# A change to a kernel

A Trainium2 kernel in Tile. Each change is traced through the code before it is run; then its result is given, and at the end why.

## The inputs

From the reference program:

~~~python
D_MODEL = 1024
BATCH = 1
SEQ = 256
DEPTH = 2
D_MIX = D_MODEL
CONV_CH = D_MIX // 2
SGU_CH = D_MIX - CONV_CH
CONV_GROUPS = 8
SGU_HEADS = 4
SGU_HEAD_DIM = SGU_CH // SGU_HEADS
CONV_WIDTH = 31
CHUNK = 128
D_IN = 2 * CONV_CH + 2 * SGU_CH
D_FF = 2816
N_EXPERTS = 8
TOP_K = 2
N_DENSE = (DEPTH + 1) // 2
N_MOE = DEPTH // 2
EPS = 1e-6
DEPTH_2 = 1
N_META = 16
BLOCK = 128
PAD = BLOCK - N_META
HEAD_DIM = 64
SB_HEADS = 8
SB_WIDTH = SB_HEADS * HEAD_DIM
SWA_Q_HEADS = 16
SWA_KV_HEADS = 2
SWA_GROUP = SWA_Q_HEADS // SWA_KV_HEADS
SWA_WIDTH = SWA_Q_HEADS * HEAD_DIM
SWA_KV_WIDTH = SWA_KV_HEADS * HEAD_DIM
WINDOW = 128
ROPE_THETA = 10000.0
RMS_EPS = 1e-6
SPLITS = (SB_WIDTH, SB_WIDTH, SB_WIDTH, SWA_WIDTH, SWA_KV_WIDTH, SWA_KV_WIDTH, SB_WIDTH, SWA_WIDTH, D_MODEL, D_MODEL)
IN_COLS = sum(SPLITS)
_drawn_inputs = setup_inputs
def setup_inputs(seed=0):
    out = dict(first_inputs(seed))
    for name, value in second_inputs(seed + 1).items():
        if name != "x":
            out[name + "_2"] = value
    return out
def setup_inputs(seed=0):
    import zlib
    import numpy as np
    out = dict(_drawn_inputs(seed))
    spreads = {}
    factors = {'conv_nb': 3.478,
     'sgu_nb': 3.863,
     'norm_gain_2': 7.977,
     'attn_sinks_2': 8.0,
     'final_norm_gain_2': 2.707}
    for name, (base, spread) in spreads.items():
        noise = np.random.default_rng([zlib.crc32(name.encode()), seed]).standard_normal(out[name].shape)
        drawn = base * np.exp(spread * noise) if base else spread * noise
        out[name] = __import__('jax').numpy.asarray(drawn.astype(out[name].dtype))
    for name, factor in factors.items():
        out[name] = (out[name] * factor).astype(out[name].dtype)
    return out
~~~

## The kernel

This version passes the check below. Parts that the changes do not touch are left out, as marked.

~~~python
from collections import deque
from contextlib import ExitStack
import numpy as np
import concourse.bass as bass
import concourse.tile as tile
from concourse import mybir
F32 = mybir.dt.float32
F32R = mybir.dt.float32r
I32 = mybir.dt.int32
AF = mybir.ActivationFunctionType
ALU = mybir.AluOpType
AX = mybir.AxisListType
PSUM = bass.MemoryType.PSUM
P = 128
D = 1024
S = 256
KD = 8
CW = 31
FF = 2816
NE = 8
NFT = FF // P
NCH = FF // 256
# ... lines 23 to 41 left out
HD = 64
NM = 16
NK = NM + S
# ... lines 45 to 48 left out
def consts_c():
# ... lines 50 to 54 left out
    half = HD // 2
# ... lines 56 to 60 left out
    t2 = np.arange(S - NM, S)[None, :] + NM
# ... lines 62 to 132 left out
class Stream:
# ... lines 134 to 137 left out
        self.raw, self.parts, self.live = {}, {}, []
        self.cut, self.late, self.lent = cut, set(), []
    def add(self, pool, nraw, nhl, late=False):
        raws = [(pool.tile([P, 2048], F32, tag="raw%d" % i, name="raw"),) for i in range(nraw)]
        hls = [[pool.tile([P, 1024], F32R, tag="w%s%d" % (t, i), name="w" + t) for t in ("hi", "lo")]
               for i in range(nhl)]
        self.raw_free.extend(raws)
        self.hl_free.extend(hls)
        if late:
            self.late.update(id(t) for t in raws + hls)
# ... lines 148 to 185 left out
    def split(self, u):
        nc = self.nc
        while self.ns < min(u, 2 * len(self.plan)):
            r, h = divmod(self.ns, 2)
            hl = self.early(r, self.hl_free) or self.slot(self.hl_free, r >= self.cut)
            if hl is None:
                return
            if r >= self.nf:
                self.fetch(1)
            t = self.raw[r]
            src = t[h] if len(t) == 2 else t[0][:, h * 1024:h * 1024 + 1024]
            nc.scalar.activation(hl[0], src, AF.Copy)
            pool = self.plan[r][1]
            (nc.gpsimd if pool is True or pool and pool[h] else nc.vector).tensor_sub(hl[1], src, hl[0].bitcast(F32))
            if h:
                self.raw.pop(r)
                self.raw_free.append(t)
            self.parts[self.ns] = hl
            self.ns += 1
    def ahead(self, n):
        self.split(self.pos + n)
        self.fetch()
    def release(self, n=None):
        n = len(self.live) if n is None else n
        self.hl_free.extend(self.live[:n])
        self.live = self.live[n:]
# ... lines 212 to 222 left out
class K:
    RAW, HL = (2, 5), (4, 2)
    def __init__(self, nc, tc, I, O, stop=None):
        self.nc, self.tc, self.I, self.O, self.stop = nc, tc, I, O, stop
# ... lines 227 to 230 left out
    def t1(self, name, dt=F32):
        return self.sm.tile([P, S], dt, tag="t1", name=name, bufs=10)
    def rstd(self, ssq, n, add=0.0):
# ... lines 234 to 236 left out
        nc.vector.tensor_scalar(v, ssq, add, EPS, op0=ALU.add, op1=ALU.add)
# ... lines 238 to 250 left out
    def square(self, b, n):
        if n == 0:
            self.xn[b] = (self.sm.tile([P, D], F32, tag="xn", name="xn", bufs=2),
                          self.sm.tile([P, 2], F32, tag="ss", name="ss", bufs=2))
        xn, ss = self.xn[b]
        c = slice(n * 512, n * 512 + 512)
        self.nc.scalar.activation(xn[:, c], self.x[:, b, c], AF.Square, scale=1.0 / 32, accum_out=ss[:, n:n + 1])
    def norm_r(self, b):
        ss = self.xn[b][1]
        return self.rstd(ss[:, 0:1], 1, ss[:, 1:2])
    def norm_xn(self, b, grow, r=None):
        nc = self.nc
        xn = self.xn[b][0]
        r = self.norm_r(b) if r is None else r
        for h in range(2):
            c = slice(h * 512, h * 512 + 512)
            g = grow[h] if isinstance(grow, list) else grow[:, c]
            nc.vector.scalar_tensor_tensor(xn[:, c], self.x[:, b, c], r, g, op0=ALU.mult, op1=ALU.mult)
        return xn
    def transpose_split(self, xn, hH, hL, off, tag="tr", then=None):
        nc = self.nc
        for q in range(2):
# ... lines 273 to 275 left out
            pv = p.rearrange("p (k t) -> p k t", k=4)
            dst = (slice(None), slice(q * 4, q * 4 + 4), slice(off, off + P))
            nc.scalar.activation(hH[dst], pv, AF.Copy)
            nc.vector.tensor_sub(hL[dst], pv, hH[dst].bitcast(F32))
            if then:
                then(q)
    def split_small(self, src, hi, lo):
        nc = self.nc
        nc.scalar.activation(hi, src, AF.Copy)
        nc.vector.tensor_sub(lo, src, hi.bitcast(F32))
    def mm3(self, out, lh, rh, start, stop):
        mm = self.nc.tensor.matmul
        (a, b), (c, d) = lh, rh
        mm(out, a, c, start=start, stop=False)
        mm(out, a, d, start=False, stop=False)
        mm(out, b, c, start=False, stop=stop)
# ... lines 292 to 294 left out
    def plan(self):
        I = self.I
# ... lines 297 to 299 left out
        if self.stop != "CX":
            p += mix(0)
            p.append(gu(0))
            for i in range(NCH):
                p.append(gu(2 * i + 1))
                if i + 1 < NCH:
                    p.append(gu(2 * i + 2))
                p.append((I["w_d"][i], False))
            p += mix(1)
        self.plan_a = list(p)
        if self.stop in ("M0", "F0", "A"):
            return p
        if self.stop != "CX":
            N = NE * NCH
            for c in range(N + 1):
                if c < N:
                    p += [(I["w_moe"][c * 3 + q], c + q == 0 and (False, True)) for q in range(2)]
                if c:
                    p.append((I["w_moe"][(c - 1) * 3 + 2], False))
        if self.stop != "B":
            p += [(I["w_c"][i], i == 1 or 17 <= i < 24 or (False, i == 0)) for i in range(35)]
        return p
    def run(self):
        nc, tc = self.nc, self.tc
        with ExitStack() as es:
# ... lines 325 to 327 left out
            self.cs = en(tc.tile_pool(name="cs", bufs=1))
            self.sm = en(tc.tile_pool(name="sm", bufs=1))
            ring = en(tc.tile_pool(name="ring", bufs=1))
            self.ph = en(tc.tile_pool(name="ph", bufs=1, side="right"))
            self.x = self.cs.tile([P, 2, D], F32, tag="x", name="x")
            self.con = self.cs.tile([P, C_BD], F32, tag="con", name="con")
            self.ident = self.con[:, C_ID:C_ID + P]
            self.cp = self.cs.tile([P, 2 * CP_L + 64 + KD], F32, tag="cp", name="cp")
# ... lines 336 to 341 left out
            self.W.add(ring, self.RAW[0], self.HL[0], True)
            nc.sync.dma_start(self.x[:, 0, :], self.I["x"][:, 0, :])
            if self.stop != "CX":
                g0 = self.sm.tile([1, D], F32, tag="row", name="g0", bufs=2)
# ... lines 346 to 351 left out
            if self.stop != "CX":
                with tc.tile_pool(name="ringx", bufs=1) as ringx:
                    self.W.add(ringx, self.RAW[1], self.HL[1])
                    with tc.tile_pool(name="pa", bufs=1) as self.pa:
                        self.phase_a()
                    if self.stop in ("M0", "F0", "A"):
                        return self.dump()
                    with tc.tile_pool(name="pb", bufs=1) as self.pb:
                        self.phase_b()
                    if self.stop == "B":
                        return self.dump()
                    self.W.drop()
            else:
                self.c_loads()
                self.c_g2()
                self.c_meta()
# ... lines 368 to 374 stand in the diff
        for b in range(2):
            self.nc.sync.dma_start(self.O["out"][0, b * P:(b + 1) * P, :], self.x[:, b, :])
    def phase_a(self):
        nc, I = self.nc, self.I
        self.W.fetch(1)
        nc.sync.dma_start(self.cp, I["cp"])
# ... lines 381 to 397 left out
    def warm(self, n, tag="tr"):
        p = self.pt(tag, "warm")
        for _ in range(n):
# ... lines 401 to 403 left out
    def new_h(self):
        return [self.ph.tile([P, KD, S], F32R, tag="hx%d" % i, name="h") for i in (2, 3)]
    def pump(self, n=1000, until=None):
        while n > 0 and (until is None or self.bg[until]):
# ... lines 408 to 410 left out
            for q in act[:n]:
                q.pop(0)()
            n -= len(act[:n])
    def spread(self, g):
        ps = [self.pt("acc", "row") for _ in range(2)]
# ... lines 416 to 419 left out
    def sgu_const(self, l):
        nc, I = self.nc, self.I
# ... lines 422 to 426 left out
        self.wsT.append(w)
        self.sg2.append(sb)
# ... lines 429 to 432 left out
    def router_gain(self):
        r0 = 2 * CP_L
        self.gr = self.cp[:, r0:r0 + KD * NE].rearrange("p (k e) -> p k e", k=KD)
        self.nc.vector.tensor_mul(self.gr, self.gr, self.cp[:, r0 + KD * NE:r0 + KD * NE + KD]
                                  .unsqueeze(2).to_broadcast([P, KD, NE]))
    def sgu_const2(self, l):
# ... lines 439 to 442 left out
        for h in range(4):
            c = l * CP_L + CP_SNB + h
            nc.vector.scalar_tensor_tensor(sb[:, h, :], p[:, h * P:(h + 1) * P], self.cp[:, c:c + 1],
                                           sb[:, h, :], op0=ALU.mult, op1=ALU.add)
    def mixer(self, l, late=None):
        nc, W, pa, cp = self.nc, self.W, self.pa, self.cp
        base = l * CP_L
        self.hH, self.hL = h = self.new_h()
        yH = pa.tile([P, KD, S], F32R, tag="yH", name="yH")
        yL = pa.tile([P, KD, S], F32R, tag="yL", name="yL")
# ... lines 453 to 455 left out
        pv = [self.pt("mm"), None]
        def vproj(b, ks=range(8)):
            for k in ks:
                self.mm3(pv[b], [t[:, k, b * P:(b + 1) * P] for t in h], ws[k], k == 0, k == 7)
        if l == 0:
            W.split(2)
# ... lines 462 to 464 left out
            ws = W.next(4, ahead=0)
            ws += W.next(4, ahead=0, keep=True)
            vproj(0, range(4))
            W.ahead(1)
            self.transpose_split(self.xns[1], *h, P)
            vproj(0, range(4, 8))
            W.ahead(2)
        else:
            self.transpose_split(self.xns[0], *h, 0)
            self.square(1, 1)
            r1 = self.norm_r(1)
            ws = W.next(4, ahead=0)
            self.xns[1] = self.norm_xn(1, self.grow, r1)
            ws += W.next(4, ahead=0, keep=True)
            vproj(0, range(4))
            self.transpose_split(self.xns[1], *h, P)
            W.ahead(1)
            vproj(0, range(4, 8))
            W.ahead(2)
# ... lines 484 to 486 left out
        st = self.sm.tile([P, 2, 4, 6], F32, tag="st", name="st")
        mv = self.sm.tile([P, 2, 4, 2], F32, tag="mv", name="mv")
        nm = self.sm.tile([P, 8], F32, tag="nm", name="nm")
        def vstat(b):
            nc.scalar.activation(v[:, b, :], pv[b], AF.Gelu)
# ... lines 492 to 496 left out
        pc = [self.pt("acc", "pc") for _ in range(4)]
# ... lines 498 to 524 left out
        pv[1] = self.pt("tr")
# ... lines 526 to 557 left out
            self.lend(NE * NCH, self.ph.tile([P, 2048], F32, tag="hx3", name="raw"))
            self.lend(NCH + 2, self.ph.tile([P, 2048], F32, tag="hx2", name="raw"))
# ... lines 560 to 569 left out
        def g_out(hp):
# ... lines 571 to 580 left out
            hi, lo = yH[:, 4 + 2 * hp:6 + 2 * hp, :], yL[:, 4 + 2 * hp:6 + 2 * hp, :]
# ... lines 582 to 601 left out
        wo(0, wb, 6, ns=(0,))
# ... lines 603 to 608 left out
        wo(0, wb, 6, ns=(1,))
# ... lines 610 to 637 left out
        wo(0, wd, 2, ks=(0,))
# ... lines 639 to 642 left out
        wo(1, wc, 0, ns=(0,))
# ... lines 644 to 647 left out
        wo(1, wc, 0, ns=(1,))
        W.release(2)
        W.ahead(2 if l else 1)
        wo(1, wd, 2, ks=(0,))
# ... lines 652 to 665 left out
    def t2(self, name, dt=F32):
        return self.sm.tile([P, 512], dt, tag="t2", name=name, bufs=2)
# ... lines 668 to 679 left out
    def gln1(self, pc, l, j, full=True):
# ... lines 681 to 693 left out
        pc, sq = g
# ... lines 695 to 700 left out
        pc = g[0]
# ... lines 702 to 707 left out
        pc, cs = g
        self.nc.scalar.activation(cs, pc[:, :S], AF.Copy)
        self.nc.vector.tensor_mul(cs, pc[:, S:], cs)
    def gln5b(self, g, l, j, yH):
# ... lines 712 to 714 left out
        pc = g[0][:, S:]
        nc.scalar.activation(pc, cs, AF.Silu, scale=cp[:, g0:g0 + 1], bias=cp[:, b0:b0 + 1])
        nc.scalar.activation(yH[:, j, :], pc, AF.Copy)
    def gln6(self, g, j, yH, yL):
        self.nc.vector.tensor_sub(yL[:, j, :], g[0][:, S:], yH[:, j, :].bitcast(F32))
    def preload(self, func):
        self.nc.scalar.preload_act_table(func)
    def ffn(self):
        nc, W = self.nc, self.W
# ... lines 724 to 728 left out
        r1 = self.norm_r(1)
        w = [W.next(8, ahead=1), None]
        self.xns[1] = self.norm_xn(1, self.grow, r1)
        w[1] = W.next(8, ahead=0, keep=True)
        av = []
        for b in range(2):
            p = self.pt("mm")
            for f in range(2):
                for k in range(8):
                    self.mm3(p[:, f * S:(f + 1) * S], [t[:, k, b * P:(b + 1) * P] for t in h], w[f][k], k == 0, k == 7)
                    if (b, f, k) == (0, 1, 3):
                        self.transpose_split(self.xns[1], *h, P, "acc")
                        W.ahead(2)
            pv = p.rearrange("p (f g c) -> p f g c", f=2, g=2)
            a = self.t1("a")
            v = a.rearrange("p (f c) -> p f c", f=2)
            nc.scalar.activation(v, pv[:, :, 0, :], AF.Silu)
            nc.vector.tensor_mul(v, v, pv[:, :, 1, :])
            av.append(a)
        acc = [[self.pt("acc") for _ in range(2)] for _ in range(2)]
        def gu(f, mid=None):
# ... lines 750 to 755 left out
            s = self.t2("s")[:, :S]
# ... lines 757 to 759 left out
            self.split_small(s, *act[f])
        def down(f, b, w, n):
            c = slice(n * 512, n * 512 + 512)
            self.mm3(acc[b][n], [t[:, b * P:(b + 1) * P] for t in act[f]], [t[:, c] for t in w[f % 2]],
                     f == 0, f == NFT - 1)
        def turn():
            for f in range(2):
                act[f] = (self.t1("aH", F32R), self.t1("aL", F32R))
                p = self.pt("tr")
                for b in range(2):
                    nc.tensor.transpose(p[:, b * P:(b + 1) * P], av[b][:, f * P:(f + 1) * P], self.ident)
                self.split_small(p[:, :S], *act[f])
        gu(2, turn)
# ... lines 773 to 791 left out
        wg = W.next(8, ahead=2, keep=True)
# ... lines 793 to 795 left out
        s = self.t2("s")[:, :S]
# ... lines 797 to 799 left out
        self.split_small(s, *act[f])
        W.hl_free.extend(W.live[2:4])
        del W.live[2:4]
        w2 = W.next(2, ahead=2, keep=True)
# ... lines 804 to 815 left out
    def phase_b(self):
# ... lines 817 to 821 left out
        N = NE * NCH
        act, aT, y = {}, {}, {}
        comb = []
        for c in range(N + 1):
            e, i = divmod(c, NCH)
            if c < N:
                p = self.pt("mm", "gu")
                self.gate_up(p, e, 0)
            if c == 0:
                for q in (2, 3):
                    self.gather(0, q)
                rest()
                self.onehot_t(0)
# ... lines 835 to 841 stand in the diff
            if comb:
                comb.pop(0)()
            if 0 < c <= N:
                e1, i1 = divmod(c - 1, NCH)
# ... lines 846 to 858 stand in the diff
            if c < N and e % 2 == 1 and e + 1 < NE:
                if i == 4:
                    self.onehot(e // 2 + 1)
                elif 5 <= i <= 8:
                    self.gather(e // 2 + 1, i - 5)
                elif i == 9:
# ... lines 865 to 867 left out
            if c == N - 4:
                self.tc.mark_branch_hint_location("most", engines=[getattr(mybir.EngineType, e) for e in ("PE", "DVE", "Activation", "Pool", "SP")])
            if c == N - 3:
                self.overflow()
            if self.stop != "B":
                if c == 60:
                    self.c_loads()
                elif c == 64:
                    self.c_g2()
                elif c == 66:
                    self.c_rows()
                elif c == 68:
# ... lines 880 to 888 stand in the diff
        nc, pb = self.nc, self.pb
        V, A, mm = nc.vector, nc.scalar, nc.tensor.matmul
        lend = self.lend
        lend(NCH, *[pb.tile([P, D], F32, tag="yy", name="raw", bufs=2) for _ in range(2)])
        self.xnH = pb.tile([P, 2, D], F32R, tag="xnH", name="xnH")
        hf = pb.tile([P, KD, S], F32, tag="hx1", name="hf")
        self.xnL = pb.tile([P, 2, D], F32R, tag="xnL", name="xnL")
        sm = lambda n, name: pb.tile([P, n], F32, tag=name, name=name)
        be = lambda t: t.rearrange("p (b e) -> p b e", b=2)
        lg, ps = self.pt("mm", "lg"), self.pt("mm", "pos")[:, 0:16]
        cmp, rk, sel, self.posm = self.t1("cmp")[:, :128], sm(16, "rk"), sm(16, "sel"), sm(16, "posm")
        tri = self.con[:, C_TRI:C_TRI + P]
        half = lambda b: slice(b * NE, (b + 1) * NE)
        def turn(b, engs):
            for q in range(2):
                p = self.pt("acc", "ht")
                for k in range(4):
                    c = (q * 4 + k) * P
                    nc.tensor.transpose(p[:, k * P:(k + 1) * P], self.x[:, b, c:c + P], self.ident)
                d = hf[:, q * 4:q * 4 + 4, b * P:(b + 1) * P]
                pv = p.rearrange("p (k t) -> p k t", k=4)
                if engs[q] is V:
                    V.tensor_copy(d, pv)
                else:
                    A.activation(d, pv, AF.Copy)
        def logits(b):
            for k in range(KD):
                mm(lg[:, half(b)], hf[:, k, b * P:(b + 1) * P], self.gr[:, k, :], start=(k == 0), stop=(k == KD - 1))
        def split_hi(b):
            A.activation(self.xnH[:, b, :], xn[b], AF.Copy)
# ... lines 919 to 921 left out
        turn(0, (A, V))
        turn(1, (A, A))
# ... lines 924 to 929 left out
        lend(60, *[self.sm.tile([P, D], F32, tag="row", name="raw", bufs=2) for _ in range(2)])
# ... lines 931 to 933 left out
        for b in range(2):
            V.tensor_scalar(rk[:, half(b)], lg[:, half(b)], r[b], None, op0=ALU.mult)
# ... lines 936 to 940 left out
        V.tensor_reduce(sel, cmp.rearrange("p (e f) -> p e f", f=NE), axis=AX.X, op=ALU.add)
        V.tensor_scalar(sel, sel, 1.5, None, op0=ALU.is_lt)
        mm(ps, tri, sel, start=True, stop=False)
        mm(ps[:, half(1)], self.ones, sel[:, half(0)], start=False, stop=True)
        self.warm(10, "acc")
        split_lo(1)
        lend(60, *[self.sm.tile([P, D], F32, tag="xn", name="raw", bufs=2) for _ in range(2)])
        V.scalar_tensor_tensor(self.posm, sel, -FAR, ps, op0=ALU.mult, op1=ALU.add)
        self.onehot(0)
        self.W.release()
        self.W.ahead(4)
        def rest():
            ex, m1 = sm(16, "ex"), sm(3, "m1")
# ... lines 954 to 956 left out
            A.activation(ex, ex, AF.Exp)
            self.preload(AF.Silu)
            pc = self.pt("acc", "count")
            mm(pc[:, 0:NE], self.ones, sel[:, half(0)], start=True, stop=False)
            mm(pc[:, 0:NE], self.ones, sel[:, half(1)], start=False, stop=True)
            V.tensor_mul(ex, ex, sel)
            V.tensor_reduce(m1, be(ex), axis=AX.X, op=ALU.add)
            V.reciprocal(m1, m1)
            self.gate = sm(16, "gate")
            V.tensor_mul(be(self.gate), be(ex), m1.unsqueeze(2).to_broadcast([P, 2, NE]))
            V.tensor_reduce(cm, pc[:, 0:NE], axis=AX.X, op=ALU.max)
            self.cnt = pb.tile([P, 1], I32, tag="cnt", name="cnt")
            V.tensor_copy(self.cnt, cm)
        return rest
    def onehot(self, pr):
        oh = self.pb.tile([P, 2, 2, P], F32R, tag="oh", name="oh", bufs=2)
# ... lines 973 to 976 left out
    def onehot_t(self, pr):
        nc = self.nc
        oh = self.pairs[pr][0]
        ohT = self.sm.tile([P, 4, P], F32R, tag="t2", name="ohT", bufs=2)
# ... lines 981 to 985 left out
        nc.scalar.activation(ohT, p.rearrange("p (i t) -> p i t", i=4), AF.Copy)
        self.pairs[pr][1] = ohT
    def new_hx(self, pr):
        return [(self.ph if e % 3 == 2 else self.pb).tile([P, 2, KD, P], F32R, tag="hx%d" % (e % 3), name="hx")
                for e in (2 * pr, 2 * pr + 1)]
    def gather(self, pr, q):
        nc = self.nc
        oh, _, hx = self.pairs[pr]
# ... lines 994 to 1000 left out
        pv = p.rearrange("p (k e s) -> p e k s", k=2, e=2)
        hi, lo = [[hx[j][:, i, 2 * q:2 * q + 2, :] for j in range(2)] for i in range(2)]
        for j in range(2):
            nc.scalar.activation(hi[j], pv[:, j], AF.Copy)
        for j in range(2):
            nc.vector.tensor_sub(lo[j], pv[:, j], hi[j].bitcast(F32))
    def gate_up(self, p, e, half, ahead=4):
        w = self.W.next(4, ahead=ahead)
        hx = self.pairs[e // 2][2][e % 2]
        for k in range(4):
            kk = half * 4 + k
            self.mm3(p, [hx[:, t, kk, :] for t in range(2)], w[k], kk == 0, kk == 7)
# ... lines 1013 to 1017 left out
    def act_t(self, a):
# ... lines 1019 to 1023 left out
        self.split_small(p[:, :S], *r)
# ... lines 1025 to 1029 left out
    def y_split(self, y):
        ys = [self.pb.tile([P, D], F32R, tag="yy", name=t, bufs=2) for t in ("yH", "yL")]
        for n in range(2):
            c = slice(n * 512, n * 512 + 512)
            self.split_small(y[n], ys[0][:, c], ys[1][:, c])
        return ys
    def combine(self, e, b, ys, ns=(0, 1)):
        nc = self.nc
        lhs = self.pairs[e // 2][1][:, 2 * b + e % 2, :]
        for n in ns:
            c = slice(n * 512, n * 512 + 512)
            p = self.pt("acc", "cb")
            nc.tensor.matmul(p, lhs, ys[0][:, c], start=True, stop=False)
            nc.tensor.matmul(p, lhs, ys[1][:, c], start=False, stop=True)
            xs = self.x[:, b, c]
            g = b * NE + e
            nc.vector.scalar_tensor_tensor(xs, p, self.gate[:, g:g + 1], xs, op0=ALU.mult, op1=ALU.add)
    def overflow(self):
        nc, tc, pb = self.nc, self.tc, self.pb
        mm = nc.tensor.matmul
        oh, ohT = [self.t1(n).rearrange("p (b t) -> p b t", b=2) for n in ("ov_oh", "ov_ohT")]
        h = pb.tile([P, KD, P], F32, tag="yy", name="ov_h", bufs=2)
        y = pb.tile([P, D], F32, tag="yy", name="ov_y", bufs=2)
        pm = pb.tile([P, 2], F32, tag="ov_pm", name="ov_pm")
        w = pb.tile([P, 2048], F32, tag="hx0", name="ov_w")
# ... lines 1055 to 1058 left out
        with tc.If(self.most > P, label="most"):
            for e in range(NE):
                nc.vector.memset(y, 0.0)
                for b in range(2):
                    c = b * NE + e
                    nc.vector.tensor_scalar(pm[:, b:b + 1], self.posm[:, c:c + 1], -float(P), None, op0=ALU.add)
# ... lines 1065 to 1068 left out
                for d in range(KD):
# ... lines 1070 to 1074 left out
                with tc.For_i(0, NCH, 1) as i:
# ... lines 1076 to 1088 left out
                    for m in range(2):
                        c = slice(m * 512, m * 512 + 512)
# ... lines 1091 to 1093 left out
                for b in range(2):
                    for m in range(2):
                        c = slice(m * 512, m * 512 + 512)
# ... lines 1097 to 1099 left out
                        nc.vector.scalar_tensor_tensor(xs, p, self.gate[:, g:g + 1], xs, op0=ALU.mult, op1=ALU.add)
    def c_loads(self):
        nc, cs, sm, I = self.nc, self.cs, self.sm, self.I
        mt = self.mt = sm.tile([P, D], F32, tag="xn", name="mt", bufs=2)
# ... lines 1104 to 1107 left out
    def c_row(self, p0):
        t = self.sm.tile([P, D], F32, tag="row", name="row", bufs=2)
        for h in range(2):
            c = slice(h * 512, h * 512 + 512)
            p = self.pt("tr", "row")
            self.nc.tensor.matmul(p, self.ones[p0:p0 + 1, :], self.mt[p0:p0 + 1, c], start=True, stop=True)
            self.nc.scalar.activation(t[:, c], p, AF.Copy)
        return t
    def c_g2(self):
        self.g2 = self.c_row(32)
    def c_meta(self):
        nc, cs, sm = self.nc, self.cs, self.sm
        m = self.meta
        xn = sm.tile([NM, D], F32, tag="xn", name="mx", bufs=2)
        ss = sm.tile([P, 2], F32, tag="ss", name="ms", bufs=2)
        nc.vector.memset(ss, 0.0)
        nc.scalar.activation(xn, m, AF.Square, scale=1.0 / 32, accum_out=ss[0:NM, 0:1])
        r = self.rstd(ss[:, 0:1], 1)[0:NM, :]
        nc.vector.scalar_tensor_tensor(m, m, r, self.g2[0:NM, :], op0=ALU.mult, op1=ALU.mult)
    def c_meta2(self):
        nc, m = self.nc, self.meta
# ... lines 1129 to 1156 stand in the diff
                c = (q * 4 + k) * P
                nc.tensor.transpose(p[:, k * P:(k + 1) * P], u[b][:, c:c + P], self.ident)
            pv = p.rearrange("p (k t) -> p k t", k=4)
# ... lines 1160 to 1204 stand in the diff
        R = pc.tile([1, NK], F32, tag="R", name="R")
        p = self.pt("tr", "rp")
        for b in range(2):
            mm(p[0:1, b * P:(b + 1) * P], self.r2[:, b:b + 1], self.ident, start=True, stop=True)
        V.memset(R[:, 0:NM], 1.0)
        V.tensor_copy(R[:, NM:], p[0:1, 0:S])
        self.cR = R
    def c_column2(self):
        nc, pc = self.nc, self.pc
        V, mm = nc.vector, nc.tensor.matmul
# ... lines 1215 to 1218 left out
        mm(p[0:32, 2:3], R[:, NK - 32:], one, start=True, stop=True)
        mm(p[32:48, 2:3], R[:, NK - NM:], one, start=True, stop=True)
        self.rv = pc.tile([P, 3], F32, tag="rv", name="rv")
        V.tensor_copy(self.rv[:, 0:2], p[:, 0:2])
        V.tensor_copy(self.rv[0:48, 2:3], p[0:48, 2:3])
    def phase_c(self):
        nc, pc, W, I = self.nc, self.pc, self.W, self.I
        V, A, mm = nc.vector, nc.scalar, nc.tensor.matmul
# ... lines 1227 to 1234 stand in the diff
        nc.sync.dma_start(self.cc, I["consts_c"][:, :D_NT2])
        self.sink = pc.tile([P, 16], F32, tag="sink", name="sink")
        src = I["sinks"]
        nc.sync.dma_start(self.sink, bass.AP(tensor=src.tensor, offset=src.offset, ap=[[0, P], [1, 16]]))
        hx = [t[:, :, NM:] for t in hT]
        ws = []
        pv = [self.pt("acc", "pv") for _ in range(3)]
        def v_part(t, ks):
            h = [[u[:, k, t * P:t * P + P] for u in hU] for k in range(KD)]
            for k in ks:
                for j in range(2):
# ... lines 1246 to 1265 stand in the diff
                c = (q * 4 + k) * P
                nc.tensor.transpose(p[:, k * P:(k + 1) * P], self.c_u[b][:, c:c + P], self.ident)
# ... lines 1268 to 1280 stand in the diff
        v01 = self.sm.tile([P, 2, 512], F32, tag="xn", name="v01", bufs=2)
        k3 = self.sm.tile([P, 3, NK], F32R, tag="xn", name="k3", bufs=2)
        ks = [[k3[:, 0, :], k3[:, 1, :]], [k3[:, 2, :], pc.tile([P, NK], F32R, tag="k4", name="k4")]]
        self.rep16 = self.t1("rep16")[0:48, 0:P]
        for r in (slice(0, 32), slice(32, 48)):
            nc.vector.tensor_copy(self.rep16[r].rearrange("p (h c) -> p h c", h=8),
                                  self.ident[r, r.stop - NM:r.stop].unsqueeze(1).to_broadcast([r.stop - r.start, 8, NM]))
        vl = self.t2("vl")
        def v_out():
            self.c_column2()
            rv = self.rv
# ... lines 1292 to 1301 stand in the diff
            self.proj(p[:, :n], w, h, 8, 0, P)
            return p
        self.iR = pc.tile([P, P], F32R, tag="iR", name="iR")
        A.activation(self.iR, self.ident, AF.Copy)
        self.nR = pc.tile([P, 816], F32R, tag="nR", name="nR")
        nc.gpsimd.tensor_copy(self.nR, neg[:, :816])
        self.triR = pc.tile([P, P], F32R, tag="triR", name="triR")
        A.activation(self.triR, neg[:, 816:944], AF.Copy)
        oneR = pc.tile([P, 1], F32R, tag="oneR", name="oneR")
        A.activation(oneR, self.ones[:, 0:1], AF.Copy)
        self.oneR = oneR.to_broadcast([P, P])
        for j in range(4):
            p = proj1(hT, NK)
            a, b = 2 * j, 2 * j + 1
            A.activation(kz[0:64, a, :], p[0:64, 0:S], AF.Copy)
            V.tensor_copy(kz[64:P, b, :], p[64:P, 0:S])
            V.tensor_copy(kp[0:64, j, a * NM:(a + 1) * NM], p[0:64, S:NK])
            V.tensor_copy(kp[64:P, j, b * NM:(b + 1) * NM], p[64:P, S:NK])
            if j == 0:
                v_out()
        q = pc.tile([P, 4, S], F32, tag="o4", name="q", bufs=4)
# ... lines 1323 to 1328 stand in the diff
        o = [pc.tile([P, 4, S], F32, tag="o4", name="o", bufs=4) for _ in range(3)]
        gs = [self.ph.tile([P, KD, S], F32, tag="hx2", name="gs")]
        gs += [self.sm.tile([P, 4, S], F32, tag="row", name="gw", bufs=2) for _ in range(2)]
        part = lambda g: slice(64 * g, 64 * g + 64)
        def f_k(j):
            p = proj1(hT, NK)
            turn = self.rope(p, NK, 0, 1.0)
            def rest():
                kr = turn()
                def place():
                    for g in range(2):
                        A.activation(ks[g][0][part(g)], kr[part(g)], AF.Copy)
                    for g in range(2):
                        r, o = part(g), part(1 - g)
                        hi, lo = ks[g]
                        nc.gpsimd.tensor_sub(lo[r], kr[r], hi[r].bitcast(F32))
                        for t in ks[g]:
# ... lines 1346 to 1348 left out
        def f_v(j):
            p = proj1(hT, NK)
            A.activation(vsT, p[:, :NK], AF.Copy)
            self.sw_rep(vsT)
        def f_q(j):
            p = proj1(hx, S)
            turn = self.rope(p, S, NM, 0.125)
            def rest():
                qr = turn()
                def place():
                    for g in range(2):
                        r, o = part(g), part(1 - g)
                        t = qs[j // 4][:, j % 4, g, :]
                        A.activation(t[r], qr[r], AF.Copy)
# ... lines 1363 to 1365 left out
        def f_c(dst):
            p = proj1(hx, S)
            A.activation(dst, p[:, :S], AF.Copy)
# ... lines 1369 to 1375 left out
        def F():
            late.append(next(fill)())
            later = [f() for f in late[:-1] if f]
            late[:-1] = [f for f in later if callable(f)]
        self.sb_setup1(kp, q, v01, vl)
        self.sb1(0, kz, q)
        F()
        self.sb_setup2()
        self.sb1(1, kz, q)
        F()
        for i in range(8):
            self.sb2(i)
            if i == 7:
                self.sw1(0, qs, ks)
# ... lines 1390 to 1392 left out
            if i < 6:
                self.sb1(i + 2, kz, q)
# ... lines 1395 to 1398 left out
        def silu(i):
            A.activation(z[i], z[i], AF.Silu)
        def oz(i):
            os.append([pc.tile([P, 4, S], F32R, tag="z4", name="oH", bufs=3),
                       pc.tile([P, 4, S], F32R, tag="o4", name="oL", bufs=4)])
            self.split_small(o[i], *os[i])
        def sigm(dp):
            gb = gs[0][:, 2 * dp:2 * dp + 2, :]
            gw = gs[1 + dp // 2][:, 2 * (dp % 2):2 * (dp % 2) + 2, :]
            for g in (gb, gw):
                A.activation(g, g, AF.Sigmoid)
            return gb, gw
        pt0 = pc.tile([P, 2, 8, P], F32, tag="m8", name="pt0", bufs=2)
        self.sw["pt0"] = pt0
        for j in range(8):
# ... lines 1414 to 1419 left out
            if j < 7:
                self.sw1(j + 1, qs, ks)
# ... lines 1422 to 1441 left out
        mH, mL = [pool.tile([P, KD, S], F32R, tag=t, name="mg", bufs=n) for pool, t, n in ((pc, "m8", 2), (self.ph, "hx3", 1))]
        acc = [[self.pt("acc") for _ in range(2)] for _ in range(2)]
        def wo(w, k, ns=(0, 1), bs=(0, 1)):
            for b in bs:
                for n in ns:
# ... lines 1447 to 1476 left out
        half = [slice(h * 512, h * 512 + 512) for h in range(2)]
# ... lines 1478 to 1481 left out
        def root(b):
            ss = self.xn[b][1]
# ... lines 1484 to 1486 left out
        def scale(b, h, rs):
# ... lines 1488 to 1497 left out
        r1 = root(1)
# ... lines 1499 to 1503 left out
        nc, pc, cc = self.nc, self.pc, self.cc
        mm = nc.tensor.matmul
# ... lines 1506 to 1526 left out
        return self.pc.tile([P, 400], F32, tag="lb", name=name, bufs=6)
# ... lines 1528 to 1530 left out
        nc.scalar.activation(l, l, AF.Exp, scale=-1.0)
# ... lines 1532 to 1534 left out
    def sb1(self, h, kz, q):
        nc = self.nc
        mm = nc.tensor.matmul
# ... lines 1538 to 1544 left out
        hl = [self.pc.tile([P, 400], F32R, tag=t, name=t, bufs=2) for t in ("sH", "sL")]
# ... lines 1546 to 1550 left out
        mm = nc.tensor.matmul
# ... lines 1552 to 1564 left out
        mm = nc.tensor.matmul
# ... lines 1566 to 1575 left out
    def rope(self, p, n, pos0, scale):
# ... lines 1577 to 1580 left out
        def turn():
            cos, sin = cc[:, D_COS + pos0:D_COS + pos0 + n], cc[:, D_SIN + pos0:D_SIN + pos0 + n]
            for d in range(4):
                a, b = slice(32 * d, 32 * d + 32), slice(32 * (d ^ 1), 32 * (d ^ 1) + 32)
                nc.gpsimd.tensor_mul(rt[a, :n], qt[b, :n], sin[b])
            nc.gpsimd.tensor_mul(qt[:, :n], qt[:, :n], cos)
            nc.gpsimd.tensor_add(qt[:, :n], qt[:, :n], rt[:, :n])
            return qt[:, :n]
# ... lines 1589 to 1594 left out
        nc, pc, cc = self.nc, self.pc, self.cc
# ... lines 1596 to 1610 left out
        nc, pc = self.nc, self.pc
        mm = nc.tensor.matmul
# ... lines 1613 to 1652 left out
        mm = nc.tensor.matmul
# ... lines 1654 to 1666 left out
        mm = nc.tensor.matmul
# ... lines 1668 to 1688 left out
        mm = nc.tensor.matmul
# ... lines 1690 to 1698 left out
def kernel(**inputs):
# ... lines 1700 to 1703 left out
    I = {k: nc.dram_tensor(k, v.shape, mybir.dt.from_np(v.dtype), kind="ExternalInput").ap() for k, v in arrays.items()}
# ... lines 1705 to 1709 left out
~~~

## The check

Each version is built for the chip and then run in the instruction-level simulator with its race detector on. The run must end, and the outputs must be finite and agree with the reference within bounds. A version can fail by a data race, a semaphore race, a deadlock, NaN or inf, wrong values, a read of memory that it has not written, or a refusal by the build. The simulator fills memory that was never written with NaN and refuses most reads of bytes that still belong to an earlier tile. Tile gives a tile its slot at its first write; tiles of one tag take their slots in the order in which the code first writes them, while other ready work may be reordered; a deadlock over slots is found when the kernel is built.

## Change 1, to the kernel above

~~~diff
--- before.py
+++ after.py
@@ -368,7 +368,8 @@
                 self.c_rows()
                 self.c_meta2()
                 with tc.tile_pool(name="pj", bufs=1) as pj:
-                    self.c_enter([lambda ns: 0] * 2)
+                    self.c_ready()
+                    self.c_enter(0, None)
             with tc.tile_pool(name="pc", bufs=1) as self.pc:
                 self.phase_c()
     def dump(self):
@@ -835,7 +836,7 @@
             if 0 < c < N:
                 aT[c - 1] = self.act_t(act.pop(c - 1))
             if c < N:
-                self.gate_up(p, e, 1, 2 if c == N - 1 else 4)
+                self.gate_up(p, e, 1)
                 act[c] = self.silu_mul(p)
             if c == N - 1 and self.stop != "B":
                 nc.scalar.preload_act_table_set("natural_log_exp_and_others")
@@ -846,13 +847,16 @@
                 if i1 == 0:
                     y[e1] = [self.pt("acc", "y") for _ in range(2)]
                 w = self.W.next(2, ahead=4 if c < N - 1 else 2)
-                if c == N and self.stop != "B":
-                    self.c_ready()
                 for n in range(2):
                     self.down(y[e1], aT[c - 1], i1, w, n)
                     if c == N - 1 and n == 0:
                         aT[c] = self.act_t(act.pop(c))
-                        self.W.ahead(4)
+                        if self.stop != "B":
+                            self.c_ready()
+                            self.W.ahead(4)
+                if c == N and self.stop != "B":
+                    self.c_enter(e1, y.pop(e1))
+                    return
                 if i1 == NCH - 1:
                     ys = self.y_split(y.pop(e1))
                     comb = [lambda b=b, e1=e1, ys=ys, **kw: self.combine(e1, b, ys, **kw) for b in range(2)]
@@ -880,9 +884,6 @@
                     self.c_meta()
                 elif c == 70:
                     self.c_meta2()
-        if self.stop != "B":
-            self.c_enter(comb)
-            return
         for f in comb:
             f()
     def routing(self):
@@ -1129,28 +1130,38 @@
         p = self.pt("tr", "mp")
         for k in range(KD):
             nc.tensor.transpose(p[:, k * NM:(k + 1) * NM], m[:, k * P:(k + 1) * P], self.ident[0:NM, 0:NM])
-        self.hT = [self.ph.tile([P, KD, NK], F32R, tag="hx2", name="hT")]
-        p = p[:, 0:P].rearrange("p (k t) -> p k t", k=KD)
-        h = self.hT[0]
-        self.split_small(p, h[:, :, 0:NM], h[:, :, NM:2 * NM])
+        h = self.ph.tile([P, KD, NK], F32R, tag="hx2", name="hT")
+        self.hT = [h]
+        self.split_small(p[:, 0:P].rearrange("p (k t) -> p k t", k=KD), h[:, :, 0:NM], h[:, :, NM:2 * NM])
         nc.vector.tensor_mul(self.g2, self.g2, self.gf)
     def c_rows(self):
         self.gf = self.c_row(64)
     def c_ready(self):
-        nc = self.nc
-        self.hT.append(self.ph.tile([P, KD, NK], F32R, tag="hx3", name="hT"))
-        nc.vector.tensor_copy(self.hT[1][:, :, 0:NM], self.hT[0][:, :, NM:2 * NM].bitcast(F32))
+        h = self.ph.tile([P, KD, NK], F32R, tag="hx3", name="hT")
+        self.nc.gpsimd.tensor_copy(h[:, :, 0:NM], self.hT[0][:, :, NM:2 * NM].bitcast(F32))
+        self.hT.append(h)
         self.gg = [self.pt("mm", "gg") for _ in range(2)]
         for n in range(2):
-            nc.scalar.activation(self.gg[n], self.g2[:, n * 512:n * 512 + 512], AF.Copy)
-    def c_enter(self, before):
+            self.nc.vector.tensor_copy(self.gg[n], self.g2[:, n * 512:n * 512 + 512])
+    def c_enter(self, e, y):
         nc, sm = self.nc, self.sm
         V, A = nc.vector, nc.scalar
         u = [sm.tile([P, D], F32, tag="xn", name="xn", bufs=2) for _ in range(2)]
         half = [slice(h * 512, h * 512 + 512) for h in range(2)]
+        ss = self.css = sm.tile([P, 4, 2], F32, tag="ss4", name="ss4", bufs=2)
+        junk = self.t2("junk")
+        if y:
+            ys = [self.pb.tile([P, D], F32R, tag="yy", name=t, bufs=2) for t in ("yH", "yL")]
+        def split(n):
+            if y:
+                self.split_small(y[n], *[t[:, half[n]] for t in ys])
         def add(b, n):
-            before[b](ns=(n,))
+            if y:
+                self.combine(e, b, ys, (n,))
             V.tensor_mul(u[b][:, half[n]], self.x[:, b, half[n]], self.gg[n])
+        def power(b, n, x=None):
+            A.activation(junk, self.x[:, b, half[n]] if x is None else x, AF.Square, scale=1.0 / 32,
+                         accum_out=ss[:, n + (0 if x is None else 2), b:b + 1])
         def turn(b, q):
             p = self.pt("tr")
             for k in range(4):
@@ -1160,45 +1171,33 @@
             dst = (slice(None), slice(q * 4, q * 4 + 4), slice(NM + b * P, NM + (b + 1) * P))
             A.activation(self.hT[0][dst], pv, AF.Copy)
             return lambda: V.tensor_sub(self.hT[1][dst], pv, self.hT[0][dst].bitcast(F32))
+        split(0)
+        add(0, 0)
+        split(1)
         self.W.release()
+        self.W.ahead(3)
+        add(1, 0)
+        power(0, 0)
+        lo = turn(0, 0)
+        lo()
+        add(0, 1)
+        add(1, 1)
         self.W.ahead(4)
-        ss = self.css = sm.tile([P, 4, 2], F32, tag="ss4", name="ss4", bufs=2)
-        junk = self.t2("junk")
-        def power(b, n):
-            A.activation(junk, self.x[:, b, half[n]], AF.Square, scale=1.0 / 32, accum_out=ss[:, n, b:b + 1])
-        add(0, 0)
-        add(0, 1)
-        turn(0, 0)()
-        power(0, 0)
-        add(1, 0)
-        turn(0, 1)()
-        power(0, 1)
-        add(1, 1)
-        self.c_turn, self.c_u = turn, u
+        self.c_turn, self.c_u, self.c_power = turn, u, power
     def c_factor(self):
-        nc, sm, pc = self.nc, self.sm, self.pc
-        V, A, mm = nc.vector, nc.scalar, nc.tensor.matmul
+        nc, sm = self.nc, self.sm
+        V = nc.vector
         ss = self.css
         v = sm.tile([P, 2, 2], F32, tag="nv", name="nv", bufs=2)
         r = sm.tile([P, 2, 2], F32, tag="nr", name="nr", bufs=2)
-        self.r1 = r[:, 0, :]
-        junk = pc.tile([P, 512], F32, tag="kp", name="junk")
-        for b in range(2):
-            t = pc.tile([P, 4 * S], F32, tag="z4", name="y", bufs=3)
-            for n in range(2):
-                c = slice(n * 512, n * 512 + 512)
-                V.tensor_mul(t[:, c], self.x[:, b, c], self.gf[:, c])
-                if b:
-                    A.activation(junk, self.x[:, b, c], AF.Square, scale=1.0 / 32, accum_out=ss[:, n, b:b + 1])
-                A.activation(junk, t[:, c], AF.Square, scale=1.0 / 32, accum_out=ss[:, 2 + n, b:b + 1])
+        self.r1, self.r2 = r[:, 0, :], r[:, 1, :]
         V.scalar_tensor_tensor(v[:, 0, :], ss[:, 0, :], EPS, ss[:, 1, :], op0=ALU.add, op1=ALU.add)
         V.scalar_tensor_tensor(v[:, 1, :], v[:, 0, :], EPS, ss[:, 2, :], op0=ALU.mult, op1=ALU.add)
         V.tensor_add(v[:, 1, :], v[:, 1, :], ss[:, 3, :])
         nc.gpsimd.tensor_tensor(r.rearrange("p a b -> p (a b)"), v.rearrange("p a b -> p (a b)"),
                                 self.mhalf[:, 0:1].to_broadcast([P, 4]), op=ALU.pow)
-        self.r2 = r[:, 1, :]
         for b in range(2):
-            A.activation(self.c_u[b], self.c_u[b], AF.Copy, scale=r[:, 1, b:b + 1])
+            nc.scalar.activation(self.c_u[b], self.c_u[b], AF.Copy, scale=r[:, 1, b:b + 1])
     def c_column(self):
         nc, pc = self.nc, self.pc
         V, mm = nc.vector, nc.tensor.matmul
@@ -1227,8 +1226,6 @@
         hU = self.hT
         hT = [pc.tile([P, KD, NK], F32R, tag="hT%d" % i, name="hT") for i in range(2)]
         hl = self.t2("hl", F32R)[:, :KD * 48].rearrange("p (k t) -> p k t", k=KD)
-        kz = pc.tile([P, 8, S], F32, tag="m8", name="kz", bufs=2)
-        nc.gpsimd.memset(kz, 0.0)
         self.cc = pc.tile([P, D_NT2], F32, tag="cc", name="cc")
         neg = pc.tile([P, 4 * S], F32, tag="z4", name="neg", bufs=3)
         nc.sync.dma_start(neg[:, :944], I["consts_c"][:, D_NT2:])
@@ -1246,20 +1243,53 @@
                     mm(pv[t], h[k][0], ws[k][j], start=(k + j == 0), stop=False)
             for k in ks:
                 mm(pv[t], h[k][1], ws[k][0], start=False, stop=(k == 7))
+        def v_last(ks):
+            for k in ks:
+                for j in range(2):
+                    mm(pv[2][0:48, :], hl[:, k, :], ws[k][j], start=(k + j == 0), stop=(k + j == 8))
+        def hl_part(q):
+            k = slice(4 * q, 4 * q + 4)
+            nc.gpsimd.tensor_copy(hl[:, k, 0:32], hU[0][:, k, NK - 32:])
+            nc.gpsimd.tensor_copy(hl[:, k, 32:48], hU[1][:, k, NK - NM:])
+        y = [pc.tile([P, 4 * S], F32, tag="z4", name="y", bufs=3) for _ in range(2)]
+        def gain(b, n):
+            c = slice(n * 512, n * 512 + 512)
+            nc.gpsimd.tensor_mul(y[b][:, c], self.x[:, b, c], self.gf[:, c])
+        def power(b, n):
+            self.c_power(b, n, y[b][:, n * 512:n * 512 + 512])
         for i in range(4):
             ws += W.next(2, 1, 3 - i, True)
+        gain(0, 0)
         v_part(0, range(4))
-        lo = [self.c_turn(1, 0), self.c_turn(1, 1)]
+        lo = self.c_turn(1, 0)
+        lo()
+        gain(1, 0)
+        self.c_power(1, 0)
+        power(0, 0)
+        hl_part(0)
+        v_part(1, range(4))
+        lo = self.c_turn(0, 1)
+        gain(0, 1)
+        lo2 = self.c_turn(1, 1)
+        lo()
+        lo2()
+        gain(1, 1)
+        power(1, 0)
+        for b in range(2):
+            self.c_power(b, 1)
+        for b in range(2):
+            power(b, 1)
+        hl_part(1)
+        v_last(range(4))
+        W.release(2)
         v_part(0, range(4, 8))
-        for f in lo:
-            f()
-        nc.gpsimd.tensor_copy(hl[:, :, 0:32], hU[0][:, :, NK - 32:])
-        nc.gpsimd.tensor_copy(hl[:, :, 32:48], hU[1][:, :, NK - NM:])
-        v_part(1, range(4))
+        self.c_factor()
+        W.ahead(2)
         v_part(1, range(4, 8))
-        self.c_factor()
         for i in range(2):
             A.activation(hT[i][:, :, 0:NM], hU[i][:, :, 0:NM].bitcast(F32), AF.Copy)
+        kz = pc.tile([P, 8, S], F32, tag="m8", name="kz", bufs=2)
+        nc.gpsimd.memset(kz, 0.0)
         def turn(b, q):
             p = self.pt("tr")
             for k in range(4):
@@ -1268,13 +1298,14 @@
             t = p.rearrange("p (k t) -> p k t", k=4)
             dst = (slice(None), slice(q * 4, q * 4 + 4), slice(NM + b * P, NM + (b + 1) * P))
             self.split_small(t, hT[0][dst], hT[1][dst])
-        for i in range(4):
-            for k in (2 * i, 2 * i + 1):
-                for j in range(2):
-                    mm(pv[2][0:48, :], hl[:, k, :], ws[k][j], start=(k + j == 0), stop=(k + j == 8))
-            W.release(1)
-            W.ahead(2)
-            turn(i // 2, i % 2)
+        turn(0, 0)
+        v_last((4, 5))
+        turn(0, 1)
+        v_last((6, 7))
+        W.release()
+        W.ahead(2)
+        turn(1, 0)
+        turn(1, 1)
         self.c_column()
         kp = pc.tile([P, 4, P], F32, tag="kp", name="kp")
         nc.gpsimd.memset(kp, 0.0)
@@ -1292,10 +1323,6 @@
             A.activation(v01[:, 0, :], pv[0], AF.Copy, scale=rv[:, 0:1])
             V.tensor_scalar(v01[:, 1, :], pv[1], rv[:, 1:2], None, op0=ALU.mult)
             V.tensor_scalar(vl[0:48, :], pv[2][0:48, :], rv[0:48, 2:3], None, op0=ALU.mult)
-            for b in range(2):
-                x = self.x[:, b, :]
-                nc.gpsimd.tensor_scalar(x, x, self.r1[:, b:b + 1], None, op0=ALU.mult)
-                nc.gpsimd.tensor_mul(x, x, self.gf)
         def proj1(h, n):
             w = W.next(8, 1, 2)
             p = self.pt("mm", "pj")
@@ -1323,6 +1350,8 @@
         for j in range(4):
             p = proj1(hx, S)
             A.activation(q[:, j, :], p[:, :S], AF.Copy, scale=0.125)
+            if j < 2:
+                A.activation(self.x[:, j, :], y[j], AF.Copy, scale=self.r1[:, j:j + 1])
         qs = [pool.tile([P, 4, 2, S], F32R, tag=t, name="qs", bufs=n) for pool, t, n in ((pc, "m8", 2), (self.ph, "hx3", 1))]
         vsT = pc.tile([P, NK], F32, tag="vsT", name="vsT")
         z = [pc.tile([P, 4, S], F32, tag="z4", name="z", bufs=3) for _ in range(3)]
~~~

### Trace

1. Hunks in diff order.
 - `run`: the CX path calls `c_ready()` and `c_enter(0, None)`.
 - `phase_b`: the last `gate_up` looks ahead 4 instead of 2. `c_ready` moves from c == N to c == N-1, and `c_enter(e1, y.pop(e1))` followed by `return` replaces `y_split` and the tail call.
 - `c_meta2`: renaming only. `c_ready`: the copy goes to Pool and the `gg` copies (tag `mm`) to DVE.
 - `c_enter`: splits y by halves (`yy`), new order, `power` with optional operand, `junk` (`t2`), `ss4`.
 - `c_factor`: squares and gains removed.
 - `phase_c`: `kz` later (`m8`), `y` tiles (`z4`), `v_last`, `hl_part`, `gain`, `power`, new release points. `v_out` loses the x scaling, and the q loop gains it.

2. Ring at c = N-1 = 87. One raw [P,2048] gives two units of 1024, and the hi/lo ring has 4+2 = 6 pairs. The last gate_up half holds 2 live and looks ahead 4: both halves of down(N-2) and of down(N-1). 2+4 = 6, which is what every earlier round does. `W.next(2, ahead=2)` then makes down(N-2) live with down(N-1) already split. `W.ahead(4)` asks for both halves of `w_c[0]`: 2+2+2 = 6. If only non-late pairs are free there, `split` returns at `if hl is None: return`, and later calls try again.

3. Does `c_ready` now write tag `hx3` while the ring still owns it? The tile was lent with `lend(NE * NCH, ...)`. The body of `lend` is left out, so its exact cut-off is not visible. Other lends: `lend(60, ...)` for `row` and `xn` ends before `c_loads` at c == 60 takes `xn`, so the number reads as a round. For 88 that covers at most the MoE entries, the last being down(N-1). Both its halves were split by step 2 before `c_ready` runs, and its raw went back at `self.raw_free.append(t)`. Fetches afterwards are for `w_c`. No later lent use is printed, so the slot can turn over.

4. `c_ready` contents. `self.hT[0][:, :, NM:2 * NM]` was filled by `split_small` at c == 70, and `g2` was multiplied by `gf` there. The Pool copy has both operands in SBUF, which matters since the Trainium skill's PSUM page bars GpSimd from PSUM. `gg` in PSUM is written by DVE with fp32, a 4-byte dtype. Tag `mm`: the last `gu` tile was consumed by `silu_mul` earlier in the round, and c == N opens no gate tile, so the two `gg` tiles find slots and are read until `add(1, 1)`. The pending overwrite of columns 16:32 of hT[0] by `turn` comes after the Pool read in program order, so it is a tracked WAR.

5. `c_enter` with e = 7. Both `down` calls for n = 0 and 1 with i1 = 10 are issued before it. `split(0)` fills half 0 of both `yy` tiles; `add(0,0)` reads `ys[0][:, c]` and `ys[1][:, c]` for half 0 only. `split(1)` precedes `add(0,1)` and `add(1,1)`. All four (b, n) appear once. `add(1,0)` needs only half 0. The older `yy` holders (expert 6, `ov_h`, `ov_y`) have no remaining reader. Banks of `acc`: two y plus rotating `cb`; the same tiles were live under the old y_split and combine. What does the early return skip? All blocks below that point need c < N or a fixed smaller c, so nothing.

6. Tag `t2`, bufs=2: could `junk` deadlock against `ohT` or `hl`? At `power(0,0)` the slots hold ohT of pair 2 (last read by expert 5) and of pair 3. Junk takes the first. `hl` is first written in `hl_part(0)` in phase C, after every combine of expert 7, so pair 3's slot is free. Junk stays in use through `power(b, 1)`. `vl` is written in `v_out`, after junk's last write. Nobody waits on a later instruction.

7. The sums of squares. Writes to `ss`: `power(0,0)` gives [0,0]; `c_power(1,0)` [0,1]; `power(0,0)` on y [2,0]; `power(1,0)` [2,1]; `c_power(b,1)` [1,0] and [1,1]; `power(b,1)` [3,0] and [3,1]. That is eight of eight before `c_factor`. Each y half is written first by `gain`: (0,0), (1,0), (0,1), (1,1), each ahead of its power. x is final by then, as c_enter did all adds. `mhalf` and the formula are as before.

8. V projection columns. Layout: meta 0:16, b=0 at 16:144, b=1 at 144:272. `v_part(0, range(4))` reads columns 0:128, k 0..3, so it needs turn(0,0) and its lo: both done in c_enter. `v_part(1, range(4))` reads 128:256 and needs turn(1,0) with `lo()`: done just before. `v_part(0/1, range(4, 8))` needs turn(0,1) and turn(1,1); both lo run earlier. Two `tr` tiles are open at once, as the old list of two lambdas also had. All four hi/lo quarter blocks are covered.

9. `hl_part(0)` copies k 0..3, columns 240:272 hi and 256:272 lo, after turn(1,0); `hl_part(1)` k 4..7 after `lo2()`. `v_last(range(4))` reads only k 0..3. Accumulation flags: start at k+j = 0, stop at k=7, j=1 (sum 8); k=0..3 reach at most 4, k=4,5 at most 6. One start and one stop. pv[2] stays open across other groups, but the Trainium skill's PSUM page says `first_mm` clears only its own bank and quadrants, and each pv is its own bank.

10. Releases: ws is 4 units of two k each, 3-i ahead, so all 4 are live. `W.release(2)` frees the units for k 0..3; their readers v_part(0), v_part(1) and v_last(range(4)) are all above it. `W.ahead(2)` takes those two. Later `W.release()` follows v_last((6, 7)), the last reader of ws. The following `W.ahead(2)` finds its units done. `proj1` then has 2 of 4 pairs free. Closed.

11. `c_u` is scaled in place by `c_factor`; all four unscaled transposes were issued earlier, and the four scaled ones follow. The next `xn` tiles, `v01` and `k3`, come after the last of them.

12. Tag `z4`, bufs=3: neg, y[0], y[1]. The tiles `z` come after the q loop; y[j] is last read at `A.activation(self.x[:, j, :], y[j], ...)` for j = 0, 1. neg's readers nR and triR are earlier. The z tiles can take slots in order. `m8`: kz then qs[0], unchanged order, and the memset of kz precedes the partial copies. `kp` loses a tenant. No tag grows, so no space sum is needed.

13. Values of x: formerly x·r1·gf on Pool; now (x·gf)·r1 on ScalarE, same up to rounding. `gf` (tag `row`) has its last reader in `gain`, before `gw` takes the slot. Readers of the old x are all above. The scale operand is a [P,1] view of `r`, the same form as in `c_factor`.

14. Weighing. Every traced access has its producer first and each slot turnover goes forward. The riskiest is the earlier claim of `hx3` in `c_ready`, closed by down(N-1) being split before it; the residue is the unseen `lend`. The forecast is a pass.

Verdict before the run: it passes the check (chance of passing: 88 in 100).

### Result

The version passed the check. It also gave the right result on a Trainium2 chip.

## Why change 1 passed

A near version deadlocked:

~~~text
DeadlockException: Deadlock detected!
Tile hT_8631 (needed by I-8633, InstTensorTensor from kernel.py::285) is waiting for a slot of tag 'hx3' of pool 'ph' (bufs=1); all of that tag's slots are held by raw_3376.
If the tiles on a line above must be live at the same time, raise bufs= for their tag or give some of them another tag.
  line 1731, in kernel: with tile.TileContext(nc) as tc:
~~~

From that version to this one:

~~~diff
--- before.py
+++ after.py
@@ -1131,10 +1131,14 @@
         for k in range(KD):
             nc.tensor.transpose(p[:, k * NM:(k + 1) * NM], m[:, k * P:(k + 1) * P], self.ident[0:NM, 0:NM])
-        self.hT = [self.ph.tile([P, KD, NK], F32R, tag="hx%d" % i, name="hT") for i in (2, 3)]
-        self.split_small(p[:, 0:P].rearrange("p (k t) -> p k t", k=KD), *[t[:, :, 0:NM] for t in self.hT])
+        h = self.ph.tile([P, KD, NK], F32R, tag="hx2", name="hT")
+        self.hT = [h]
+        self.split_small(p[:, 0:P].rearrange("p (k t) -> p k t", k=KD), h[:, :, 0:NM], h[:, :, NM:2 * NM])
         nc.vector.tensor_mul(self.g2, self.g2, self.gf)
     def c_rows(self):
         self.gf = self.c_row(64)
     def c_ready(self):
+        h = self.ph.tile([P, KD, NK], F32R, tag="hx3", name="hT")
+        self.nc.gpsimd.tensor_copy(h[:, :, 0:NM], self.hT[0][:, :, NM:2 * NM].bitcast(F32))
+        self.hT.append(h)
         self.gg = [self.pt("mm", "gg") for _ in range(2)]
         for n in range(2):
~~~

The place most likely to break is the slot of `hx3` in pool `ph`, which has bufs=1. The printed line `self.lend(NE * NCH, self.ph.tile([P, 2048], F32, tag="hx3", name="raw"))` gives that slot to the weight ring. A second tile of the tag cannot be written until the ring is finished with it.

The near version first wrote both hT tiles in `c_meta2`, called at c == 70, well before 88 = `NE * NCH`. The message fits. An InstTensorTensor, likely the `tensor_sub` of `split_small`, needs a slot for `hT_8631` while `raw_3376` holds `hx3`. The lent tile was then needed by later weight rounds that come behind the waiting instruction (likely, as the body of `lend` is left out).

This version takes only `hx2` in `c_meta2` and parks the low part in `h[:, :, NM:2 * NM]`. It first writes `hx3` in `c_ready`, at c = 87. By then `w = self.W.next(2, ahead=4 if c < N - 1 else 2)` has asked for the last down weights to be split. `turn` overwrites the parked columns only after the Pool copy in program order, and Tile tracks that dependency.

The deciding rule comes from the message: all slots of a tag held means the next tile waits.

The trace in hindsight. Step 3 decided it, with step 2: it named `hx3` and the split of the last down weights before `c_ready`. It rested on left-out lines, the body of `lend`; the pass settles that doubt for the build.

Step 5 is false at "All blocks below that point need c < N or a fixed smaller c": `if i1 == NCH - 1` also stands below, and at c = 88 i1 is 10, so it would run. The return skips it, and `c_enter` does the `yy` split and the combines of expert 7 instead, so the conclusion survives.

Step 6 names the holders of `t2` though the lines around `silu_mul` are left out. The other counts hold: eight `ss` writes, six pairs in phase B, four in phase C.

To carry over. When a change moves the first write of a tile whose single-slot tag is lent to a weight ring, check that the ring's last use of the lent tile is issued before that write.
